# A change to a kernel

A Trainium2 kernel in Tile. Each change is traced through the code before it is run; then its result is given, and at the end why.

## The inputs

From the reference program:

~~~python
D_MODEL = 1024
BATCH = 1
SEQ = 1024
DEPTH = 1
CTX_LEN = 256
GRID_W = 64
D_CONV = 1024
CONV_W = 3
N_Q_HEADS = 8
N_KV_HEADS = 2
HEAD_DIM = 128
GROUP = N_Q_HEADS // N_KV_HEADS
ROPE_THETA = 10000.0
D_FF = 2816
Q_BLOCK = 128
EPS = 1e-6
N_MOD = 9
Q_W = N_Q_HEADS * HEAD_DIM
KV_W = N_KV_HEADS * HEAD_DIM
PIECE_WIDTHS = (D_CONV, D_CONV, D_CONV, Q_W, KV_W, KV_W, 2 * D_MODEL)
D_IN = int(sum(PIECE_WIDTHS))
SPLITS = tuple(int(s) for s in np.cumsum(PIECE_WIDTHS)[:-1])
kernel_name = "hybrid_shortconv_gqa_macaron_dit_layer"
_drawn_inputs = setup_inputs
def setup_inputs(seed: int = 0) -> dict:
    key = jax.random.key(seed)
    ks = jax.random.split(key, 24)
    def nrm(k, shape, scale):
        return jax.random.normal(k, shape, jnp.float32) * scale
    def gain(k, shape):
        return 1.0 + 0.1 * jax.random.normal(k, shape, jnp.float32)
    L = DEPTH
    return {
        "x": nrm(ks[0], (BATCH, SEQ, D_MODEL), 1.0),
        "c": nrm(ks[1], (BATCH, D_MODEL), 1.0),
        "ctx": nrm(ks[2], (BATCH, CTX_LEN, D_MODEL), 1.0),
        "c_ctx": nrm(ks[3], (D_MODEL,), 1.0),
        "w_mod": nrm(ks[4], (L, D_MODEL, N_MOD * D_MODEL), 0.5 * D_MODEL ** -0.5),
        "b_mod": nrm(ks[5], (L, N_MOD * D_MODEL), 0.02),
        "norm1_g": gain(ks[6], (L, D_MODEL)),
        "norm2_g": gain(ks[7], (L, D_MODEL)),
        "norm3_g": gain(ks[8], (L, D_MODEL)),
        "ffn1_w_in": nrm(ks[9], (L, D_MODEL, 2 * D_FF), D_MODEL ** -0.5),
        "ffn1_w_out": nrm(ks[10], (L, D_FF, D_MODEL), D_FF ** -0.5),
        "w_in": nrm(ks[11], (L, D_MODEL, D_IN), D_MODEL ** -0.5),
        "conv_w": nrm(ks[12], (L, CONV_W, D_CONV), CONV_W ** -0.5),
        "q_norm_g": gain(ks[13], (L, HEAD_DIM)),
        "k_norm_g": gain(ks[14], (L, HEAD_DIM)),
        "w_branch_conv": nrm(ks[15], (L, D_CONV, D_MODEL), D_CONV ** -0.5),
        "w_branch_attn": nrm(ks[16], (L, Q_W, D_MODEL), Q_W ** -0.5),
        "w_out": nrm(ks[17], (L, D_MODEL, D_MODEL), D_MODEL ** -0.5),
        "ffn2_w_in": nrm(ks[18], (L, D_MODEL, 2 * D_FF), D_MODEL ** -0.5),
        "ffn2_w_out": nrm(ks[19], (L, D_FF, D_MODEL), D_FF ** -0.5),
        "final_g": gain(ks[20], (D_MODEL,)),
    }
def setup_inputs(seed=0):
    import zlib
    import numpy as np
    out = dict(_drawn_inputs(seed))
    spreads = {}
    factors = {'ctx': 8.0,
     'c_ctx': 5.192,
     'b_mod': 2.722,
     'norm1_g': 3.453,
     'norm3_g': 4.015,
     'q_norm_g': 8.0,
     'k_norm_g': 8.0}
    for name, (base, spread) in spreads.items():
        noise = np.random.default_rng([zlib.crc32(name.encode()), seed]).standard_normal(out[name].shape)
        drawn = base * np.exp(spread * noise) if base else spread * noise
        out[name] = __import__('jax').numpy.asarray(drawn.astype(out[name].dtype))
    for name, factor in factors.items():
        out[name] = (out[name] * factor).astype(out[name].dtype)
    return out
~~~

## The kernel

This version passes the check below. Parts that the changes do not touch are left out, as marked.

~~~python
import math
from contextlib import ExitStack
import concourse.bass as bass
import concourse.tile as tile
from concourse import mybir
from concourse._compat import with_exitstack
from concourse.masks import make_identity
F32 = mybir.dt.float32
F32R = mybir.dt.float32r
I32 = mybir.dt.int32
AF = mybir.ActivationFunctionType
ALU = mybir.AluOpType
AX = mybir.AxisListType
PSUM = bass.MemoryType.PSUM
DRAM = bass.MemoryType.DRAM
P = 128
D = 1024
KD = D // P
L = 1024
CT = 256
FF = 2816
NH = FF // P
HD = 128
# ... lines 24 to 28 left out
O_BG, O_CG, O_VC, O_Q, O_K, O_V, O_GC, O_GA = 0, 1024, 2048, 3072, 4096, 4352, 4608, 5632
C0, C1, CC = ("l", 0, 512), ("l", 512, 512), ("c", 0, CT)
A_BUFS = 38
W_BUFS = 4
AHEAD = 2
SLOT = 1024
# ... lines 35 to 61 left out
):
    nc = tc.nc
    act, dve, pool, pe, sp = nc.scalar, nc.vector, nc.gpsimd, nc.tensor, nc.sync
    const = ctx.enter_context(tc.tile_pool(name="const", bufs=1))
    apool = ctx.enter_context(tc.tile_pool(name="apool", bufs=A_BUFS))
    wpool = ctx.enter_context(tc.tile_pool(name="wpool", bufs=5))
# ... lines 68 to 70 left out
    dram = ctx.enter_context(tc.tile_pool(name="dram", bufs=1, space=DRAM))
    n_tiles = [0]
    def uniq(s):
        n_tiles[0] += 1
        return f"{s}_{n_tiles[0]}"
    def atile(name, shape=(P, SLOT), dt=F32):
        return apool.tile(list(shape), dt, tag="A", name=uniq(name))
    def ttile(name, n=512, dt=F32):
        t = tpool.tile([P, 512], dt, tag="t", name=uniq(name))
        return t[:, :n]
    def small(name, n, dt=F32):
        return spool.tile([P, n], dt, tag=f"s{n}_{name}", name=uniq(name))
    def ps_s(n=512):
        return psum.tile([P, 512], F32, tag="s", name=uniq("ps"), bufs=5)[:, :n]
    def ps_t(n=512):
        return psum.tile([P, 512], F32, tag="t", name=uniq("pt"), bufs=2)[:, :n]
    def ps_o(n=512):
        return psum.tile([P, 512], F32, tag="o", name=uniq("po"), bufs=1)[:, :n]
    strict = [False]
    def matmul(out, w, x, start, stop, pinned=False):
        inst = pe.matmul(out, w, x, start=start, stop=stop)
        if pinned or strict[0]:
# ... lines 93 to 100 stand in the diff
        if pinned or strict[0]:
            tc.keep_in_program_order(inst)
    ident = const.tile([P, P], F32, name="ident")
    make_identity(nc, ident[:])
    ones = const.tile([P, 1], F32, name="ones")
    dve.memset(ones[:], 1.0)
    ones_r = const.tile([P, 1], F32R, name="ones_r")
    act.copy(out=ones_r[:], in_=ones[:])
# ... lines 109 to 111 left out
    def load_vectors(group, rows):
        raw = ttile("vraw", P)
# ... lines 114 to 121 left out
        dst = bcol[:] if group == "b" else cols[:, n_vec[0] : n_vec[0] + r0]
# ... lines 123 to 130 left out
    modl = const.tile([P, 72], F32, name="modl")
    modc = const.tile([P, 40], F32, name="modc")
    def split(src, hi, lo, lo_eng=None, hi_eng=None):
        if hi_eng is dve:
            dve.tensor_copy(out=hi, in_=src)
        else:
            act.copy(out=hi, in_=src)
        (lo_eng or dve).tensor_sub(out=lo, in0=src, in1=hi.bitcast(F32))
    def load_w(src, shape, lo_eng=None):
        raw = wpool.tile([P, SLOT], F32, tag="raw", name=uniq("raw"), bufs=3)
# ... lines 141 to 169 stand in the diff
        dve.tensor_scalar(
            out=y[:].bitcast(I32), in0=a.bitcast(I32), scalar1=-0.5, scalar2=1597463007.0,
            op0=ALU.mult, op1=ALU.add,
        )
        for _ in range(3):
            dve.scalar_tensor_tensor(out=t[:], in0=y[:], scalar=-0.5, in1=y[:], op0=ALU.mult, op1=ALU.mult)
            dve.tensor_mul(out=t[:], in0=t[:], in1=a)
            dve.scalar_tensor_tensor(out=y[:], in0=t[:], scalar=1.5, in1=y[:], op0=ALU.add, op1=ALU.mult)
        return y
    def rstd_cols(accs, n, dim):
        nt = n // P
        pss = ps_t(nt)
        for j in range(nt):
            for i, acc in enumerate(accs):
                matmul(
                    pss[:, j : j + 1], acc[:, j * P : (j + 1) * P], ones[:], start=(i == 0),
                    stop=(i == len(accs) - 1), pinned=True,
                )
        a = small("rs_a", nt)
        dve.tensor_scalar(out=a[:], in0=pss, scalar1=dim * EPS, scalar2=None, op0=ALU.add)
        return rsqrt_cols(a[:], nt)
    def bcast(y, n):
        pr = ps_t(n)
# ... lines 193 to 217 stand in the diff
                        )
                yield
            parts = []
            for acc in accs:
# ... lines 222 to 228 stand in the diff
                matmul(pm[:1], ones_r[:], ah, start=True, stop=False, pinned=True)
                matmul(pm[:1], ones_r[:], al, start=False, stop=True, pinned=True)
                row = ttile("mrow")
                act.copy(out=row[:1], in_=pm[:1])
                mcol = small("mcol", 4)
                for j in range(4):
                    sp.dma_start(out=mcol[:, j : j + 1], in_=row[:1, j * P : (j + 1) * P])
                c0 = m * 8 + half * 4
                dve.tensor_add(out=mod[:, c0 : c0 + 4], in0=mcol[:], in1=bcol[:, c0 : c0 + 4])
            yield
    def fetch_mod(m, half):
        raws = []
        for kk in range(KD // 2):
            raw = atile("rawm", (P, 2, 512))
            o = m * D + half * 512
            load(out=raw[:], in_=w_mod[0, kk * 256 : (kk + 1) * 256, o : o + 512].rearrange("(a p) n -> p a n", p=P))
            raws.append(raw)
        return raws
    def first_mod(m, half, raws):
        sc = silu_c[:].rearrange("p (v k) -> p k v", k=KD)
        pr = ps_s()
# ... lines 250 to 252 left out
        act.copy(out=row[:2], in_=pr[:2])
# ... lines 254 to 258 left out
        for v, mod in enumerate((modl, modc)):
            dve.tensor_add(out=mod[:, c0 : c0 + 4], in0=pv2[:, v], in1=bcol[:, c0 : c0 + 4])
    def norm_gain(name, m, gname):
        g = {}
        for s, mod in (("l", modl), ("c", modc)):
            if s == "c" and m >= 5:
                continue
            t = const.tile([P, 8], F32, name=f"{name}_{s}")
            dve.tensor_scalar(
                out=t[:], in0=mod[:, (m + 1) * 8 : (m + 2) * 8], scalar1=1.0, scalar2=math.sqrt(D),
                op0=ALU.add, op1=ALU.mult,
            )
            o = voff[gname]
            dve.tensor_mul(out=t[:], in0=t[:], in1=cols[:, o : o + 8])
            g[s] = t
        return g
    def half_gate(name, m):
        g = {}
        for s, mod in (("l", modl), ("c", modc)):
            if s == "c" and m >= 5:
                continue
            t = const.tile([P, 8], F32, name=f"{name}_{s}")
# ... lines 281 to 295 stand in the diff
        for k in range(KD):
            sq = (acc, acc2)[k] if k < 2 else ttile("sq", n)
            act.activation(out=sq, in_=xs(k, ch), func=AF.Square)
            if k >= 2:
                a, eng = ((acc, dve), (acc2, pool))[k % 2]
                eng.tensor_add(out=a, in0=a, in1=sq)
        dve.tensor_add(out=acc, in0=acc, in1=acc2)
        return acc
    def modulated_norm(xs, hh, hl, ch, gain, mod, m):
        s, o, n = ch
        acc = sum_squares(xs, ch)
        yield
        y = rstd_cols([acc], n, D)
        yield
        pr = bcast(y, n)
        for k in range(KD):
            if k == KD // 2:
                yield
            t = ttile("nt", n)
            dve.tensor_mul(out=t, in0=xs(k, ch), in1=pr)
            dve.tensor_scalar(
                out=t, in0=t, scalar1=gain[s][:, k : k + 1], scalar2=mod[s][:, m * 8 + k : m * 8 + k + 1],
                op0=ALU.mult, op1=ALU.add,
            )
            split(t, hh(k, ch), hl(k, ch), dve if k % 3 == 0 else pool)
        yield
    mods = {"l": modl, "c": modc}
    def run(steps, n=None):
        if n is None:
            for _ in steps:
                pass
# ... lines 327 to 406 stand in the diff
            self.r[i][k] = t
        def modulated(self, out, k, ch, pr):
            dve.tensor_mul(out=out, in0=self.xs(k, ch), in1=pr)
            act.activation(
# ... lines 411 to 433 stand in the diff
            sq = self.acc[0] if d == 0 else ttile("sq")
            act.activation(out=sq, in_=self.xs(d, C1), func=AF.Square)
            if d == KD - 1:
                self.acc.append(sq)
            elif d:
                dve.tensor_add(out=self.acc[0], in0=self.acc[0], in1=sq)
        def norm1(self):
            y = rstd_cols(self.acc, 512, D)
            yield
            pr = bcast(y, 512)
            yield
            for k in range(4):
                f = self.h0[k]
                t22 = ttile("h22")
                if self.plain:
                    self.r[0][k] = atile("h12", (P, 2, 512))
                    t12 = self.r[0][k][:, 0]
                else:
                    t12 = ttile("h12")
                self.modulated(t12, k, C1, pr)
                self.modulated(t22, k + 4, C1, pr)
                self.keep(3, k, t22)
                t1, t2 = ttile("nt"), ttile("nt")
                t3 = ttile("nt")
                pool.tensor_sub(out=t1, in0=t12, in1=f[:, 0])
                dve.tensor_sub(out=t3, in0=t22, in1=t12)
                self.keep(7, k, t3)
                dve.tensor_sub(out=t2, in0=t22, in1=t1)
                self.keep(5, k, t1, pool)
                self.keep(6, k, t2)
                dve.tensor_sub(out=t2, in0=t2, in1=f[:, 1])
                self.keep(4, k, t2, pool)
                yield
        def part_second(self, k):
            t = self.r[0][k]
            h = atile("r0", (P, 2, 512), F32R)
            split(t[:, 0], h[:, 0], h[:, 1])
            self.r[0][k] = h
# ... lines 472 to 519 stand in the diff
            act.copy(out=u, in_=self.product(1))
# ... lines 521 to 528 stand in the diff
                run(norm, 1)
# ... lines 530 to 541 stand in the diff
            p5 = self.product(5)
            dve.tensor_add(out=v, in0=v, in1=p5)
            dve.tensor_add(out=u, in0=u, in1=p5)
            dve.tensor_add(out=u, in0=u, in1=self.product(3))
            return u, v
        def ffn(self, w_o, gate, last_chunks, after):
            def hidden(a, b, j, ch):
                if j % 2 == 0:
                    t = atile("hid", (P, 2, 512), F32R)
                    g = t[:, 0], t[:, 1]
                else:
                    g = ttile("gh", dt=F32R), ttile("gl", dt=F32R)
                act.activation(out=a, in_=a, func=AF.Silu)
                dve.tensor_mul(out=a, in0=a, in1=b)
# ... lines 556 to 562 stand in the diff
                for j in js:
                    u, c = self.next_first()
# ... lines 565 to 577 stand in the diff
                    s, o, n = ch
                    full = (C0, C1)[o // 512]
                    a = o - full[1]
                    for dt in range(KD):
                        po = ps_s(n)
                        c = (dt % 4) * P
                        terms = []
                        for j in (2 * pr, 2 * pr + 1):
                            wt = ws[j, dt // 4]
                            gh, gl = hid[j, full]
                            terms.append((wt[:, 0, c : c + P], wt[:, 1, c : c + P], gh[:, a : a + n], gl[:, a : a + n]))
                        mm3(po, terms)
                        dve.scalar_tensor_tensor(
                            out=xs(dt, ch), in0=po, scalar=gate[:, dt : dt + 1], in1=xs(dt, ch),
                            op0=ALU.mult, op1=ALU.add,
# ... lines 593 to 599 stand in the diff
        toks = []
        for j in range(n // P):
            t = atile("xtok")
            load(out=t[:], in_=src[o + j * P : o + (j + 1) * P, :])
# ... lines 604 to 615 stand in the diff
    load_vectors("b", [("b", b_mod[0])])
    first_mod(1, 0, fetch_mod(1, 0))
# ... lines 618 to 653 stand in the diff
            run(norm1, 1)
        elif t == 3:
            run(turnc)
            load_vectors(1, [
                ("g2", norm2_g[0]), ("g3", norm3_g[0]), ("gf", final_g), ("qg", q_norm_g[0]),
# ... lines 659 to 713 stand in the diff
        a1, b1 = mix.third(u, v)
        return (C0, a0, b0), (C1, a1, b1)
    def gate(dst, j, ch, g):
        act.activation(out=g, in_=g, func=AF.Sigmoid)
        sp.dma_start(out=dst[j, :, ch[1] : ch[1] + 512], in_=g)
    for i in range(KD):
        u = atile("u")
        for ch, cg, vc in mixed():
            dve.tensor_mul(out=u[:, ch[1] : ch[1] + 512], in0=cg, in1=vc)
        run(normc2, 1)
        for ch, bg, gc in mixed():
# ... lines 725 to 728 left out
            for j in (0, 2):
                a, b = max(o, 1 - j), min(o + 512, L + 1 - j)
                ya = y[:, a - o : b - o]
                dve.scalar_tensor_tensor(
                    out=ya, in0=u[:, a + j - 1 : b + j - 1], scalar=col(f"w{j}", i), in1=ya, op0=ALU.mult, op1=ALU.add
                )
            dve.tensor_mul(out=y, in0=y, in1=bg)
            sp.dma_start(out=yd[i, :, o : o + 512], in_=y)
        if i % 2:
            for ch, g0, g1 in mixed():
                gate(gad, i - 1, ch, g0)
                gate(gad, i, ch, g1)
# ... lines 741 to 749 stand in the diff
            for h in range(2)
        ]
    def proj_256(ps, w, ch, o):
        mm3(ps, [
            (h_hi(k, ch)[:, o : o + P], h_lo(k, ch)[:, o : o + P], w[k // 4][0][:, k % 4], w[k // 4][1][:, k % 4])
# ... lines 755 to 765 left out
        ch = CC if kt < 2 else C0 if kt < 6 else C1
# ... lines 767 to 772 left out
        sp.dma_start(out=rope_t[i][:], in_=rope[i])
# ... lines 774 to 778 left out
    def heads2(w, ch, g, dst):
# ... lines 780 to 782 left out
        for b in range(nt // 2):
            ps = ps_s()
# ... lines 785 to 820 left out
        for h in range(2):
            pt = ps_t(n)
            for j in range(nt):
                src = xt[j // 2][:, (j % 2) * 256 + h * HD : (j % 2) * 256 + (h + 1) * HD]
# ... lines 825 to 833 left out
        for ch in (C0, C1):
# ... lines 835 to 845 left out
    before = iter(())
# ... lines 847 to 850 left out
        before = h
# ... lines 852 to 854 left out
    for ch in (C0, C1):
# ... lines 856 to 862 left out
        for ch in (C0, C1):
# ... lines 864 to 878 left out
    class Unit:
        def __init__(self, hd, ch):
            self.hd, self.ch, self.g = hd, ch, hd // (NQ // NKV)
        def begin(self):
            o = self.ch[1]
            self.qs = wpool.tile([P, 2, 512], F32R, tag="wl", name=uniq("qs"), bufs=W_BUFS)
            split(q_f[self.hd][:, o : o + 512], self.qs[:, 0], self.qs[:, 1])
            self.pc = atile("pc", (P, 4, CT))
# ... lines 887 to 899 left out
                pl = wpool.tile([P, SLOT], F32, tag="raw", name=uniq("pl"), bufs=3)
# ... lines 901 to 913 left out
        def turn(self, kt):
            pt = ps_t()
            for qt in range(4):
                src = self.pc[:, qt, kt * P : (kt + 1) * P] if kt < 2 else self.pl[qt][:, (kt - 2) * P : (kt - 1) * P]
                transpose(pt[:, qt * P : (qt + 1) * P], src)
            pts = wpool.tile([P, 2, 512], F32R, tag="wh", name=uniq("pts"), bufs=W_BUFS)
            split(pt, pts[:, 0], pts[:, 1])
            return pts
        def values(self, kt, pts):
            if kt == 0:
                self.po = ps_o()
            po = self.po
# ... lines 926 to 929 left out
        def output(self):
# ... lines 931 to 934 left out
            pr = ps_t()
# ... lines 936 to 941 left out
        def second(self):
            turned = {}
            for kt in range(10 + AHEAD):
                if kt < 10:
                    turned[kt] = self.turn(kt)
                if kt >= AHEAD:
                    self.values(kt - AHEAD, turned.pop(kt - AHEAD))
                yield
            self.output()
# ... lines 951 to 953 left out
    def merge(j, ch):
# ... lines 955 to 958 left out
        sp.dma_start(out=ga, in_=gad[j, :, o : o + 512])
        sp.dma_start(out=z, in_=zd[j, :, o : o + 512])
        ps = ps_s()
# ... lines 962 to 973 left out
    for u in units[1:]:
        before = units[units.index(u) - 1].second()
# ... lines 976 to 979 left out
        run(before)
    before = units[-1].second()
    run(before, 4)
    merge(0, C0)
    run(before, 4)
    merge(1, C0)
    run(before)
    for j in range(KD):
# ... lines 988 to 1006 stand in the diff
            ])
            dve.scalar_tensor_tensor(
                out=xs(d, ch), in0=ps, scalar=modl[:, 40 + d : 41 + d], in1=xs(d, ch), op0=ALU.mult, op1=ALU.add
            )
            if ch == C1:
                fast.square(d)
# ... lines 1013 to 1020 left out
    def final(ch):
        s, o, n = ch
        acc = sum_squares(xs, ch)
# ... lines 1024 to 1030 left out
        for j in range(n // P):
            ot = atile("ot")
            for half in range(2):
                pt = ps_s()
# ... lines 1035 to 1042 left out
    last_chunks = (C0, ("l", 512, 256), ("l", 768, 256))
# ... lines 1044 to 1070 left out
def kernel(**inputs):
# ... lines 1072 to 1078 left out
    for name in _INS:
        a = _np.ascontiguousarray(inputs[name])
        arrays[f"in_{name}_dram"] = a
        args.append(nc.dram_tensor(f"in_{name}_dram", a.shape, _mybir.dt.from_np(a.dtype), kind="ExternalInput").ap())
    a = _rope_tables()
    arrays["in_rope_dram"] = a
    args.append(nc.dram_tensor("in_rope_dram", a.shape, _mybir.dt.from_np(a.dtype), kind="ExternalInput").ap())
    for i, (shape, dtype) in enumerate(_OUTS):
        dt = _mybir.dt.from_np(_np.dtype(dtype))
        args.append(nc.dram_tensor(f"out_{i}_dram", shape, dt, kind="ExternalOutput").ap())
# ... lines 1089 to 1093 left out
~~~

## The check

Each version is built for the chip and then run in the instruction-level simulator with its race detector on. The run must end, and the outputs must be finite and agree with the reference within bounds. A version can fail by a data race, a semaphore race, a deadlock, NaN or inf, wrong values, a read of memory that it has not written, or a refusal by the build. The simulator fills memory that was never written with NaN and refuses most reads of bytes that still belong to an earlier tile. Tile gives a tile its slot at its first write; tiles of one tag take their slots in the order in which the code first writes them, while other ready work may be reordered; a deadlock over slots is found when the kernel is built.

## Change 1, to the kernel above

~~~diff
--- before.py
+++ after.py
@@ -93,8 +93,7 @@
             tc.keep_in_program_order(inst)
     def load(out, in_):
         inst = sp.dma_start(out=out, in_=in_)
-        if strict[0]:
-            tc.keep_in_program_order(inst)
+        tc.keep_in_program_order(inst)
     def transpose(out, in_, pinned=False):
         n = in_.shape[0]
         inst = pe.transpose(out, in_, ident[:n, :n])
@@ -141,29 +140,19 @@
         hi = wpool.tile([P, SLOT], F32R, tag="wh", name=uniq("wh"), bufs=W_BUFS)
         lo = wpool.tile([P, SLOT], F32R, tag="wl", name=uniq("wl"), bufs=W_BUFS)
         a, b = shape
-        load(out=raw[:].rearrange("p (a b) -> p a b", a=a), in_=src)
-        split(raw[:], hi[:], lo[:], lo_eng)
-        v = lambda t: t[:].rearrange("p (a b) -> p a b", a=a)
+        n = a * b
+        v = lambda t: t[:, :n].rearrange("p (a b) -> p a b", a=a)
+        load(out=v(raw), in_=src)
+        split(raw[:, :n], hi[:, :n], lo[:, :n], lo_eng)
         return v(hi), v(lo)
     def load_cols(w, o, lo_eng=None):
         return load_w(w[:, o : o + P].rearrange("(k p) n -> p k n", p=P), (KD, P), lo_eng)
-    def load_rows(w, r, lo_eng=None):
-        return load_w(w[r : r + P, :].rearrange("p (k n) -> p k n", n=P), (KD, P), lo_eng)
     def mm3(ps, terms, k0=0, k1=None):
         last = len(terms) - 1
         for i, (wh, wl, xh, xl) in list(enumerate(terms))[k0:k1]:
             matmul(ps, wh, xh, start=(i == 0), stop=False)
             matmul(ps, wh, xl, start=False, stop=False)
             matmul(ps, wl, xh, start=False, stop=(i == last))
-    def mm3_together(groups, tick):
-        half = len(groups[0][1]) // 2
-        for k in range(half):
-            for ps, terms in groups:
-                mm3(ps, terms, k, k + 1)
-            tick()
-        for ps, terms in groups:
-            mm3(ps, terms, half)
-            tick()
     def rsqrt_cols(a, n):
         y = small("rs_y", n)
         t = small("rs_t", n)
@@ -193,25 +182,18 @@
         for j in range(n // P):
             transpose(pr[:, j * P : (j + 1) * P], y[:, j : j + 1].to_broadcast([P, P]), pinned=True)
         return pr
-    def later_mod(m, raws=None):
+    def later_mod(m):
         nv = 2 if m < 5 else 1
         for half in range(2):
             accs = [ttile(f"macc{v}") for v in range(nv)]
             o = m * D + half * 512
             for k in range(KD):
-                if raws is not None:
-                    raw = raws[half][k // 2][:, k % 2]
-                else:
-                    raw = ttile("rawm")
-                    load(out=raw, in_=w_mod[0, k * P : (k + 1) * P, o : o + 512])
+                raw = ttile("rawm")
+                load(out=raw, in_=w_mod[0, k * P : (k + 1) * P, o : o + 512])
                 for v in range(nv):
                     s = silu_c[:, v * 8 + k : v * 8 + k + 1]
                     if k == 0:
                         dve.tensor_scalar(out=accs[v], in0=raw, scalar1=s, scalar2=None, op0=ALU.mult)
-                    elif m == 2 and v == 1:
-                        t = ttile("mprod")
-                        act.activation(out=t, in_=raw, func=AF.Copy, scale=s)
-                        pool.tensor_add(out=accs[v], in0=accs[v], in1=t)
                     else:
                         dve.scalar_tensor_tensor(
                             out=accs[v], in0=raw, scalar=s, in1=accs[v], op0=ALU.mult, op1=ALU.add
@@ -222,7 +204,7 @@
                 ah, al = ttile("acch", dt=F32R), ttile("accl", dt=F32R)
                 split(acc, ah, al)
                 parts.append((ah, al))
-            for _ in range(3 if m == 2 else 6):
+            for _ in range(6):
                 yield
             for (ah, al), mod in zip(parts, (modl, modc)):
                 pm = ps_t()
@@ -281,15 +263,22 @@
             dve.tensor_scalar(out=t[:], in0=mod[:, m * 8 : (m + 1) * 8], scalar1=0.5, scalar2=None, op0=ALU.mult)
             g[s] = t
         return g
-    class Stream:
-        def __init__(self, name, dt, n_lat=KD, ctx_too=True):
-            self.lat = [atile(f"{name}l{k}", dt=dt) for k in range(n_lat)]
-            self.ctx = [atile(f"{name}c{k}", dt=dt) for k in range(2)] if ctx_too else None
+    class Latents:
+        def __init__(self, name):
+            self.name, self.t = name, {}
+        def pair(self, k, i):
+            if (k, i) not in self.t:
+                self.t[k, i] = atile(self.name, (P, 2, 512))
+            return self.t[k, i]
         def __call__(self, k, ch):
             s, o, n = ch
-            if s == "l":
-                return self.lat[k][:, o : o + n]
-            return self.ctx[k // 4][:, (k % 4) * CT : (k % 4 + 1) * CT]
+            a = o % 512
+            return self.pair(k % 4, o // 512)[:, k // 4, a : a + n]
+    class Context:
+        def __init__(self, name, dt=F32):
+            self.t = [atile(name, (P, 4, CT), dt) for _ in range(2)]
+        def __call__(self, k, ch=CC):
+            return self.t[k // 4][:, k % 4]
     def sum_squares(xs, ch):
         n = ch[2]
         acc, acc2 = ttile("sq_acc", n), ttile("sq_acc2", n)
@@ -327,80 +316,22 @@
         else:
             for _ in range(n):
                 next(steps, None)
-    def ffn(xs, hh, hl, w_i, w_o, gate, chunks, tick, last_chunks=None, after=lambda ch, d: None, ws0=None):
-        for pr in range(NH // 2):
-            js = (2 * pr, 2 * pr + 1)
-            hid, ws, slots = {}, {}, {}
-            def terms(j, i, ch):
-                wh, wl = ws[j][i]
-                return [(wh[:, k], wl[:, k], hh(k, ch), hl(k, ch)) for k in range(KD)]
-            def hidden(j, ch, pa, pb):
-                n = ch[2]
-                if n == CT:
-                    if "c" not in slots:
-                        slots["c"] = atile("hidc", (P, 4, CT), F32R)
-                    g = slots["c"][:, 2 * (j % 2) : 2 * (j % 2) + 2]
-                else:
-                    g = atile("hid", (P, 2, 512), F32R)[:]
-                hid[j, ch] = g
-                sa = ttile("sa", n)
-                act.activation(out=sa, in_=pa, func=AF.Silu)
-                dve.tensor_mul(out=sa, in0=sa, in1=pb)
-                split(sa, g[:, 0], g[:, 1])
-            def products(j, ch):
-                pa, pb = ps_s(ch[2]), ps_s(ch[2])
-                mm3(pa, terms(j, 0, ch))
-                tick(pr)
-                mm3(pb, terms(j, 1, ch))
-                hidden(j, ch, pa, pb)
-                tick(pr)
-            def weights(j):
-                ws[j] = load_cols(w_i, j * P), load_cols(w_i, FF + j * P)
-            if pr == 0:
-                ws.update(ws0 or {})
-                for j in js:
-                    if j not in ws:
-                        weights(j)
-                for ch in chunks:
-                    if ch == C0:
-                        pab = [ps_s() for _ in range(4)]
-                        mm3_together([(pab[i], terms(js[i // 2], i % 2, ch)) for i in range(4)], lambda: tick(0))
-                        for i, j in enumerate(js):
-                            hidden(j, ch, pab[2 * i], pab[2 * i + 1])
-                    else:
-                        for j in js:
-                            products(j, ch)
-            else:
-                for j in js:
-                    weights(j)
-                    for ch in chunks:
-                        products(j, ch)
-            wo = [load_rows(w_o, j * P) for j in js]
-            for ch in chunks if pr < NH // 2 - 1 or last_chunks is None else last_chunks:
-                s, o, n = ch
-                full = ch if s == "c" else (C0, C1)[o // 512]
-                a = o - full[1]
-                for d in range(KD):
-                    po = ps_s(n)
-                    mm3(po, [
-                        (
-                            wo[i][0][:, d], wo[i][1][:, d],
-                            hid[j, full][:, 0, a : a + n], hid[j, full][:, 1, a : a + n],
-                        )
-                        for i, j in enumerate(js)
-                    ])
-                    dve.scalar_tensor_tensor(
-                        out=xs(d, ch), in0=po, scalar=gate[s][:, d : d + 1], in1=xs(d, ch),
-                        op0=ALU.mult, op1=ALU.add,
-                    )
-                    if pr == NH // 2 - 1:
-                        after(ch, d)
+    def out_pieces(w, js):
+        ws = {}
+        for j in js:
+            t = wpool.tile([P, SLOT], F32, tag="raw", name=uniq("raw"), bufs=3)
+            load(t[:], w[j * P : (j + 1) * P, :])
+            for half in range(2):
+                wt = wpool.tile([P, 2, 512], F32R, tag="wh", name=uniq("wo"), bufs=W_BUFS)
+                split(t[:, half * 512 : (half + 1) * 512], wt[:, 0], wt[:, 1])
+                ws[j, half] = wt
+        return ws
     class Winograd:
-        FIRST = 3
-        def __init__(self, xs, gain, mod, m, pairs, plain=False):
+        def __init__(self, xs, gain, mod, m, pairs, plain=False, ahead=3, with_side=False):
             self.xs, self.gain, self.mod, self.m, self.plain = xs, gain, mod, m, plain
             self.r = {i: [None] * 4 for i in range(8)}
-            self.source, self.ahead = self.lefts(pairs), []
+            self.n_ahead, self.side, self.started, self.n_left = ahead, None, [], 0
+            self.source, self.ready = self.lefts(pairs, with_side), []
         def keep(self, i, k, src, lo_eng=None):
             t = atile(f"r{i}", (P, 2, 512), F32R)
             split(src, t[:, 0], t[:, 1], lo_eng)
@@ -411,23 +342,19 @@
                 out=out, in_=out, func=AF.Identity, scale=self.gain[:, k : k + 1],
                 bias=self.mod[:, self.m * 8 + k : self.m * 8 + k + 1],
             )
-        def norm0(self):
+        def norm0(self, in_place=False):
             acc = sum_squares(self.xs, C0)
             yield
             y = rstd_cols([acc], 512, D)
             yield
             pr = bcast(y, 512)
-            self.h0 = []
-            for k in range(4):
-                f = atile("h0", (P, 2, 512))
-                self.h0.append(f)
-                for i in range(2):
-                    self.modulated(f[:, i], k + 4 * i, C0, pr)
-                self.keep(1, k, f[:, 0])
-                self.keep(2, k, f[:, 1], pool)
-                if k == 1:
-                    yield
-            yield
+            self.h0 = [self.xs.pair(k, 0) if in_place else atile("h0", (P, 2, 512)) for k in range(4)]
+            for i in range(2):
+                for k in range(4):
+                    h = self.h0[k][:, i]
+                    self.modulated(h, k + 4 * i, C0, pr)
+                    self.keep(1 + i, k, h, pool if i else None)
+                yield
         def square(self, d):
             if d == 0:
                 self.acc = [ttile("sq_acc")]
@@ -472,48 +399,61 @@
         def parts(self, k, ch):
             t = self.r[(1, 2, 0, 3)[2 * (ch == C1) + k // 4]][k % 4]
             return t[:, 0], t[:, 1]
-        def lefts(self, pairs):
+        def lefts(self, pairs, with_side):
             def cols(src):
                 t = wpool.tile([P, SLOT], F32, tag="raw", name=uniq("raw"), bufs=3)
                 load(t[:].rearrange("p (k n) -> p k n", n=P), src.rearrange("(k p) n -> p k n", p=P))
                 return t[:, :512], t[:, 512:]
             def parts(src):
-                t = wpool.tile([P, 2, 512], F32R, tag="wl", name=uniq("wl"), bufs=W_BUFS)
+                tag = "wh" if 4 <= self.n_left < 2 * self.n_ahead - 2 else "wl"
+                self.n_left += 1
+                t = wpool.tile([P, 2, 512], F32R, tag=tag, name=uniq(tag), bufs=W_BUFS)
                 split(src, t[:, 0], t[:, 1])
                 return t
-            def rest(a, b):
+            def rest(a, b, side):
                 s1, s2, s3 = ttile("s1"), ttile("s2"), ttile("s3")
                 pool.tensor_add(out=s1, in0=b[0], in1=b[1])
                 pool.tensor_sub(out=s2, in0=s1, in1=a[0])
                 yield parts(s2)
                 pool.tensor_sub(out=s3, in0=a[0], in1=b[0])
                 yield parts(s3)
+                if side:
+                    yield parts(b[0])
                 yield parts(b[1])
                 yield parts(s1)
                 pool.tensor_sub(out=s2, in0=a[1], in1=s2)
                 yield parts(s2)
-            for a, _ in pairs[: self.FIRST]:
+            n = self.n_ahead
+            for a, _ in pairs[:n]:
                 yield from map(parts, cols(a))
             for j, (wa, wb) in enumerate(pairs):
                 a, b = cols(wa), cols(wb)
-                if j >= self.FIRST:
+                if j >= n:
                     yield from map(parts, a)
-                yield from rest(a, b)
+                yield from rest(a, b, with_side and j >= n)
+                if with_side and j < n:
+                    yield from map(parts, a + b)
         def prefetch(self, n):
-            while len(self.ahead) < n:
+            while len(self.ready) < n:
                 w = next(self.source, None)
                 if w is None:
                     break
-                self.ahead.append(w)
+                self.ready.append(w)
+        def left(self):
+            self.prefetch(4)
+            return self.ready.pop(0)
+        def terms(self, ps, w, i, k):
+            r = self.r[i][k]
+            wh, wl = (w[:, v, k * P : (k + 1) * P] for v in range(2))
+            matmul(ps, wh, r[:, 0], start=k == 0, stop=False)
+            matmul(ps, wh, r[:, 1], start=False, stop=False)
+            matmul(ps, wl, r[:, 0], start=False, stop=k == 3)
         def product(self, i):
-            self.prefetch(4)
-            w, ps = self.ahead.pop(0), ps_s()
+            w, ps = self.left(), ps_s()
             for k in range(4):
-                r = self.r[i][k]
-                wh, wl = (w[:, v, k * P : (k + 1) * P] for v in range(2))
-                matmul(ps, wh, r[:, 0], start=k == 0, stop=False)
-                matmul(ps, wh, r[:, 1], start=False, stop=False)
-                matmul(ps, wl, r[:, 0], start=False, stop=k == 3)
+                self.terms(ps, w, i, k)
+            if self.side:
+                self.side(i, w)
             return ps
         def first(self):
             u, c = ttile("u"), ttile("c")
@@ -521,8 +461,7 @@
             dve.tensor_add(out=c, in0=u, in1=self.product(2))
             return u, c
         def start(self, norm):
-            self.started = []
-            for _ in range(self.FIRST):
+            for _ in range(self.n_ahead):
                 t = wpool.tile([P, 2, 512], F32, tag="wh", name=uniq("uc"), bufs=W_BUFS)
                 u, c = t[:, 0], t[:, 1]
                 act.copy(out=u, in_=self.product(1))
@@ -530,12 +469,31 @@
                 dve.tensor_add(out=c, in0=u, in1=self.product(2))
                 self.started.append((u, c))
             run(norm)
+        def start_together(self, tick):
+            n = self.n_ahead
+            self.prefetch(2 * n)
+            ws = [self.ready.pop(0) for _ in range(2 * n)]
+            ps, uc = [ps_s() for _ in range(n)], [atile("uc", (P, 2, 512)) for _ in range(n)]
+            for k in range(4):
+                for j in range(n):
+                    self.terms(ps[j], ws[2 * j], 1, k)
+                tick()
+            for j in range(n):
+                act.copy(out=uc[j][:, 0], in_=ps[j])
+                p2 = ps_s()
+                for k in range(4):
+                    self.terms(p2, ws[2 * j + 1], 2, k)
+                dve.tensor_add(out=uc[j][:, 1], in0=uc[j][:, 0], in1=p2)
+                self.started.append((uc[j][:, 0], uc[j][:, 1]))
+                tick()
         def next_first(self):
             return self.started.pop(0) if self.started else self.first()
         def second(self, u):
             v, b = ttile("v"), ttile("b")
             dve.tensor_add(out=u, in0=u, in1=self.product(6))
             dve.tensor_add(out=v, in0=u, in1=self.product(7))
+            if self.side:
+                self.side(0, self.left())
             dve.tensor_sub(out=b, in0=v, in1=self.product(4))
             return v, b
         def third(self, u, v):
@@ -556,7 +514,7 @@
                 split(a, *g)
                 hid[j, ch] = g
             for pr in range(NH // 2):
-                hid, ws = {}, {}
+                hid = {}
                 js = (2 * pr, 2 * pr + 1)
                 if pr == 0:
                     self.start(self.norm1())
@@ -565,13 +523,7 @@
                     v, b = self.second(u)
                     hidden(c, b, j, C0)
                     hidden(*self.third(u, v), j, C1)
-                for j in (2 * pr, 2 * pr + 1):
-                    t = wpool.tile([P, SLOT], F32, tag="raw", name=uniq("raw"), bufs=3)
-                    load(t[:], w_o[j * P : (j + 1) * P, :])
-                    for half in range(2):
-                        wt = wpool.tile([P, 2, 512], F32R, tag="wh", name=uniq("wo"), bufs=W_BUFS)
-                        split(t[:, half * 512 : (half + 1) * 512], wt[:, 0], wt[:, 1])
-                        ws[j, half] = wt
+                ws = out_pieces(w_o, js)
                 if pr < NH // 2 - 1:
                     self.prefetch(3)
                 for ch in (C0, C1) if pr < NH // 2 - 1 else last_chunks:
@@ -593,7 +545,7 @@
                         )
                         if pr == NH // 2 - 1:
                             after(ch, dt)
-    xs = Stream("x", F32)
+    xs, xc = Latents("x"), Context("xc")
     def fetch_tokens(ch):
         s, o, n = ch
         src = x[0] if s == "l" else ctxt[0]
@@ -604,12 +556,12 @@
             toks.append(t)
         return toks
     def turn_tokens(ch, toks, on_act=False):
-        n = ch[2]
+        s, o, n = ch
         for k in range(KD):
             pt = (ps_o if k % 2 else ps_t)(n)
             for j, t in enumerate(toks):
                 transpose(pt[:, j * P : (j + 1) * P], t[:, k * P : (k + 1) * P])
-            (act.copy if on_act or k % 2 else dve.tensor_copy)(out=xs(k, ch), in_=pt)
+            (act.copy if on_act or k % 2 else dve.tensor_copy)(out=(xc if s == "c" else xs)(k, ch), in_=pt)
             if k % 2:
                 yield
     strict[0] = True
@@ -618,36 +570,48 @@
     t0 = fetch_tokens(C0)
     raws = fetch_mod(1, 1)
     run(turn_tokens(C0, t0))
-    h_hi, h_lo = Stream("h1h", F32R), Stream("h1l", F32R)
+    def column_pairs(w, offsets):
+        return [tuple(w[:, o : o + P] for o in ab) for ab in offsets]
+    ffn_offsets = [(j * P, FF + j * P) for j in range(NH)]
+    half1 = Winograd(xs, None, modl, 0, column_pairs(ffn1_w_in[0], ffn_offsets), ahead=4, with_side=True)
     gain1 = {}
-    norm0, norm1, normc = (modulated_norm(xs, h_hi, h_lo, ch, gain1, mods, 0) for ch in (C0, C1, CC))
+    norm0, norm1 = half1.norm0(), half1.norm1()
     run(norm0, 1)
     first_mod(1, 1, raws)
     gain1.update(norm_gain("gain1", 0, "g1"))
-    w0 = {0: (load_cols(ffn1_w_in[0], 0), load_cols(ffn1_w_in[0], FF))}
+    half1.gain = gain1["l"]
+    half1.prefetch(4)
     run(norm0, 1)
     first_mod(0, 0, fetch_mod(0, 0))
     t1 = fetch_tokens(C1)
-    w0[1] = load_cols(ffn1_w_in[0], P, pool), load_cols(ffn1_w_in[0], FF + P, pool)
+    half1.prefetch(8)
     raws = fetch_mod(0, 1)
     tx = fetch_tokens(CC)
-    raws2 = []
     run(norm0, 1)
     run(turn_tokens(C1, t1, True))
     turnc = turn_tokens(CC, tx)
-    gate1 = {}
+    hc_hi, hc_lo = [], []
+    normc = modulated_norm(xc, lambda k, ch: hc_hi[0](k), lambda k, ch: hc_lo[0](k), CC, gain1, mods, 0)
+    xd = dram.tile([KD, P, L], F32, name="xd")
+    cxd = dram.tile([2, P, 4 * CT], F32, name="cxd")
+    hd = dram.tile([NH, P, L], F32, name="hd")
+    zd = dram.tile([KD, P, L], F32, name="zd")
+    yd = dram.tile([KD, P, L], F32, name="yd")
+    gcd = dram.tile([KD, P, L], F32, name="gcd")
+    gad = dram.tile([KD, P, L], F32, name="gad")
     def all_later_mods():
-        yield from later_mod(2, raws2)
-        gate1.update(half_gate("gate1", 2))
-        for m in range(3, 9):
+        for m in range(2, 9):
             yield from later_mod(m)
-    steps, ticks = all_later_mods(), [0]
-    def tick1(pr):
+    def put(ch):
+        for k in range(KD):
+            sp.dma_start(out=xd[k, :, ch[1] : ch[1] + 512], in_=xs(k, ch))
+    ticks, steps = [0], all_later_mods()
+    def tick1():
         ticks[0] += 1
         t = ticks[0]
         if t == 1:
-            raws2.append(fetch_mod(2, 0))
-            run(norm1, 1)
+            for d in range(KD):
+                half1.square(d)
         elif t == 2:
             first_mod(0, 1, raws)
             run(norm0)
@@ -659,55 +623,148 @@
                 ("kg", k_norm_g[0]), ("w0", conv_w[0, 0]), ("w1", conv_w[0, 1]), ("w2", conv_w[0, 2]),
             ])
         elif t == 4:
+            run(norm1, 1)
+        elif t == 5:
+            put(C0)
             run(norm1)
-            raws2.append(fetch_mod(2, 1))
-        elif t == 6:
-            run(normc, 1)
-        elif t == 9:
-            run(normc, 1)
-        elif t == 10:
+            put(C1)
+            for i in range(2):
+                sp.dma_start(out=cxd[i], in_=xc.t[i][:].rearrange("p a b -> p (a b)"))
+    half1.start_together(tick1)
+    strict[0] = False
+    run(normc, 2)
+    c_acc = []
+    hid_c = {}
+    def side(j):
+        pc = ps_o()
+        def do(i, w):
+            if i not in (0, 1, 2, 4):
+                return
+            dst, k0 = pc[:, :CT] if i in (1, 2) else pc[:, CT:], 4 * (i in (2, 4))
+            for k in range(4):
+                wh, wl = (w[:, v, k * P : (k + 1) * P] for v in range(2))
+                xh, xl = hc_hi[0](k0 + k), hc_lo[0](k0 + k)
+                matmul(dst, wh, xh, start=k0 + k == 0, stop=False)
+                matmul(dst, wh, xl, start=False, stop=False)
+                matmul(dst, wl, xh, start=False, stop=k0 + k == 7)
+            if i == 4:
+                if j % 2 == 0:
+                    hid_c[j // 2] = atile("hidc", (P, 4, CT), F32R)
+                g = hid_c[j // 2]
+                sa = ttile("sa", CT)
+                act.activation(out=sa, in_=pc[:, :CT], func=AF.Silu)
+                dve.tensor_mul(out=sa, in0=sa, in1=pc[:, CT:])
+                split(sa, g[:, 2 * (j % 2)], g[:, 2 * (j % 2) + 1])
+        return do
+    def spill(a, b, j, ch):
+        act.activation(out=a, in_=a, func=AF.Silu)
+        dve.tensor_mul(out=a, in0=a, in1=b)
+        sp.dma_start(out=hd[j, :, ch[1] : ch[1] + 512], in_=a)
+    for j in range(NH):
+        late = bool(half1.started)
+        half1.side = None if late else side(j)
+        u, c = half1.next_first()
+        v, b = half1.second(u)
+        spill(c, b, j, C0)
+        spill(*half1.third(u, v), j, C1)
+        if j == 0:
+            hc_hi.append(Context("h1ch", F32R))
+            hc_lo.append(Context("h1cl", F32R))
             run(normc)
-        if t >= 5:
-            run(steps, 1 + t % 2 if pr else 2 if t < 11 else 4 if t < 14 else 1)
-        if t == 10:
-            strict[0] = False
-    gain2 = {}
+        if late:
+            do = side(j)
+            for i in (1, 2, 0, 4):
+                do(i, half1.left())
+        if j >= 2:
+            run(steps, 9)
+        if j % 2:
+            ws = out_pieces(ffn1_w_out[0], (j - 1, j))
+            if j < NH - 1:
+                half1.prefetch(3)
+            if j == 1:
+                c_acc.append(Context("cacc"))
+            g = hid_c.pop(j // 2)
+            for d in range(0, KD, 2):
+                po = ps_s()
+                for e in range(2):
+                    cc = ((d + e) % 4) * P
+                    mm3(po[:, e * CT : (e + 1) * CT], [
+                        (ws[i, d // 4][:, 0, cc : cc + P], ws[i, d // 4][:, 1, cc : cc + P], g[:, 2 * (i % 2)], g[:, 2 * (i % 2) + 1])
+                        for i in (j - 1, j)
+                    ])
+                acc = c_acc[0].t[d // 4][:, d % 4 : d % 4 + 2].rearrange("p a b -> p (a b)")
+                if j == 1:
+                    act.copy(out=acc, in_=po)
+                else:
+                    dve.tensor_add(out=acc, in0=acc, in1=po)
+    gate1 = half_gate("gate1", 2)
+    for d in range(0, KD, 2):
+        t = ttile("cx")
+        src = cxd[d // 4, :, (d % 4) * CT : (d % 4 + 2) * CT]
+        sp.dma_start(out=t, in_=src)
+        for e in range(2):
+            te = t[:, e * CT : (e + 1) * CT]
+            dve.scalar_tensor_tensor(
+                out=te, in0=c_acc[0](d + e), scalar=gate1["c"][:, d + e : d + e + 1], in1=te, op0=ALU.mult, op1=ALU.add
+            )
+        sp.dma_start(out=src, in_=t)
     wi = w_in[0]
-    mix_pairs = []
+    mix_offsets = []
     for i in range(KD):
-        mix_pairs += [(O_CG + i * P, O_VC + i * P), (O_BG + i * P, O_GC + i * P)]
+        mix_offsets += [(O_CG + i * P, O_VC + i * P), (O_BG + i * P, O_GC + i * P)]
         if i % 2:
-            mix_pairs.append((O_GA + (i - 1) * P, O_GA + i * P))
-    mix = Winograd(xs, None, modl, 3, [tuple(wi[:, o : o + P] for o in ab) for ab in mix_pairs], plain=True)
-    h_ctx = [[atile("h2c", dt=F32R) for _ in range(2)] for _ in range(2)]
-    xd = dram.tile([KD, P, L], F32, name="xd")
-    zd = dram.tile([KD, P, L], F32, name="zd")
-    yd = dram.tile([KD, P, L], F32, name="yd")
-    gcd = dram.tile([KD, P, L], F32, name="gcd")
-    gad = dram.tile([KD, P, L], F32, name="gad")
-    def ctx_part(i):
-        return lambda k, ch: h_ctx[i][k // 4][:, (k % 4) * CT : (k % 4 + 1) * CT]
-    norms2 = mix.norm0()
-    normc2 = modulated_norm(xs, ctx_part(0), ctx_part(1), CC, gain2, mods, 3)
-    def after1(ch, d):
-        if ch == C1:
-            if d == 0:
-                run(steps)
-                gain2.update(norm_gain("gain2", 3, "g2"))
-                mix.gain = gain2["l"]
-            mix.square(d)
-            sp.dma_start(out=xd[d], in_=xs.lat[d][:])
-            if d in (1, 2):
-                run(norms2, 1)
-            if d == 3:
-                run(norms2)
-        if ch == CC and d == 0:
-            after1.n1 = mix.norm1()
-            mix.prefetch(4)
-        if ch == CC and d in (1, 5):
-            run(after1.n1, 1)
-    ffn(xs, h_hi, h_lo, ffn1_w_in[0], ffn1_w_out[0], gate1, (C0, C1, CC), tick1, after=after1, ws0=w0)
-    mix.start(after1.n1)
+            mix_offsets.append((O_GA + (i - 1) * P, O_GA + i * P))
+    xs = Latents("x1")
+    mix = Winograd(xs, None, modl, 3, column_pairs(wi, mix_offsets), plain=True)
+    norms2, norm1, gain2 = mix.norm0(in_place=True), mix.norm1(), {}
+    for ch in (C0, C1):
+        o = ch[1]
+        for k in range(KD):
+            sp.dma_start(out=xs(k, ch), in_=xd[k, :, o : o + 512])
+        hs = []
+        for j in range(NH):
+            raw, h = ttile("hraw"), atile("hid", (P, 2, 512), F32R)
+            sp.dma_start(out=raw, in_=hd[j, :, o : o + 512])
+            split(raw, h[:, 0], h[:, 1])
+            hs.append(h)
+        n_done = 0
+        for ds in ((0, 1, 2), (3, 4, 5), (6, 7)):
+            ps = {d: ps_s() for d in ds}
+            for j0, j1 in ((0, 8), (8, 16), (16, NH)):
+                for d in ds:
+                    wh, wl = load_w(
+                        ffn1_w_out[0][j0 * P : j1 * P, d * P : (d + 1) * P].rearrange("(k p) n -> p k n", p=P),
+                        (j1 - j0, P),
+                    )
+                    for j in range(j0, j1):
+                        w, v = wh[:, j - j0], wl[:, j - j0]
+                        matmul(ps[d], w, hs[j][:, 0], start=j == 0, stop=False)
+                        matmul(ps[d], w, hs[j][:, 1], start=False, stop=False)
+                        matmul(ps[d], v, hs[j][:, 0], start=False, stop=j == NH - 1)
+                    n_done += 1
+                    if ch == C0:
+                        run(steps, 4)
+                    elif n_done == 1:
+                        run(steps)
+                        gain2.update(norm_gain("gain2", 3, "g2"))
+                        mix.gain = gain2["l"]
+                    elif n_done in (2, 4, 6, 8):
+                        run(norms2, 1)
+            for d in ds:
+                dve.scalar_tensor_tensor(
+                    out=xs(d, ch), in0=ps[d], scalar=gate1["l"][:, d : d + 1], in1=xs(d, ch),
+                    op0=ALU.mult, op1=ALU.add,
+                )
+                sp.dma_start(out=xd[d, :, o : o + 512], in_=xs(d, ch))
+                if ch == C1:
+                    mix.square(d)
+    mix.prefetch(4)
+    mix.start(norm1)
+    h_ctx = Context("h2ch", F32R), Context("h2cl", F32R)
+    xc = Context("xc2")
+    for i in range(2):
+        sp.dma_start(out=xc.t[i][:].rearrange("p a b -> p (a b)"), in_=cxd[i])
+    normc2 = modulated_norm(xc, h_ctx[0], h_ctx[1], CC, gain2, mods, 3)
     def mixed():
         u, a0 = mix.next_first()
         v, b0 = mix.second(u)
@@ -741,9 +798,9 @@
     for k in range(4):
         mix.part_second(k)
     def h_hi(k, ch):
-        return ctx_part(0)(k, ch) if ch == CC else mix.parts(k, ch)[0]
+        return h_ctx[0](k) if ch == CC else mix.parts(k, ch)[0]
     def h_lo(k, ch):
-        return ctx_part(1)(k, ch) if ch == CC else mix.parts(k, ch)[1]
+        return h_ctx[1](k) if ch == CC else mix.parts(k, ch)[1]
     def load_256(o):
         return [
             load_w(wi[h * 512 : (h + 1) * 512, o : o + 256].rearrange("(k p) n -> p k n", p=P), (4, 256))
@@ -988,19 +1045,16 @@
         for ch in (C0, C1):
             if (j, ch) not in ((0, C0), (1, C0)):
                 merge(j, ch)
-    xs = Stream("x2", F32, ctx_too=False)
+    xs = Latents("x2")
     gain3 = norm_gain("gain3", 6, "g3")
     gate3 = half_gate("gate3", 8)
-    fast = Winograd(xs, gain3["l"], modl, 6, [
-        tuple(ffn2_w_in[0][:, o : o + P] for o in (j * P, FF + j * P)) for j in range(NH)
-    ])
+    fast = Winograd(xs, gain3["l"], modl, 6, column_pairs(ffn2_w_in[0], ffn_offsets))
     first = fast.norm0()
     for ch in (C0, C1):
         o = ch[1]
         for d in range(KD):
             w = load_cols(w_out[0], d * P)
-            if ch == C0:
-                load(xs.lat[d][:], xd[d])
+            load(xs(d, ch), xd[d, :, o : o + 512])
             ps = ps_s()
             mm3(ps, [
                 (w[0][:, k], w[1][:, k], m_hi[k][:, o : o + 512], m_lo[k][:, o : o + 512]) for k in range(KD)
~~~

### Trace

1. The hunks, in order.
 - `load`: every sync-queue load is now kept in program order.
 - `load_w` takes shapes narrower than 1024; `load_rows` and `mm3_together` go.
 - `later_mod(m)`: always loads `rawm` itself; the pool branch for m == 2 goes.
 - `Stream` gives way to `Latents` (8 lazy tag-A tiles `[P, 2, 512]`) and `Context` (2 tag-A tiles).
 - `ffn` goes; `out_pieces` uses tags `raw` and `wh`.
 - `Winograd`: `ahead`, `with_side`, `n_left`; `parts` picks tag `wh` or `wl`; new `left`, `terms`, `start_together`.
 - `norm0(in_place)`; `second` consumes an extra left with a side.
 - FFN 1 becomes `half1`, with ticks, DRAM tiles `hd`, `xd`, `cxd`, `side`, `spill`, and a second pass over `hd`.
 - Mix, context and last FFN use the new classes.

2. `load_w`. For (8, P), n = 1024 as before. For (22 - 16, P) = (6, 128), n = 768: load, split and views all use `[:, :768]`. Are unwritten columns read? No, `v` views end at n. This closes.

3. `Latents`. For k = 5, ch = C1: `pair(1, 1)[:, 1, 0:512]`; for k = 0, C0: `pair(0, 0)[:, 0, 0:512]`. For `("l", 768, 256)`, o // 512 = 1 and a = 256. All in bounds. In `norm0`, non-in-place `h0` tiles are 4 of tag A; in place they are `pair(k, 0)`, whose halves hold k and k + 4, exactly the ones `modulated(h, k + 4 * i, ...)` writes. Each reads its own element as it writes, through a multiply with `in0=self.xs(k, ch)` and the same output. That is elementwise with equal access patterns and closes.

4. Which lefts does `half1` make at the start? It has `ahead=4`, so the first loop of `lefts` is `for a, _ in pairs[:4]: yield from map(parts, cols(a))`, 2 parts per pair, 8 in all. `half1.prefetch(4)` draws numbers 0 to 3, `half1.prefetch(8)` draws 4 to 7, and `start_together` asks for `2 * n` = 8, already present.

5. Tags of those eight. `tag = "wh" if 4 <= self.n_left < 2 * self.n_ahead - 2 else "wl"`, with the bound 2 * 4 - 2 = 6.
 - n_left 0, 1, 2, 3: `wl`.
 - n_left 4, 5: `wh`.
 - n_left 6, 7: `wl`.
 Both tags have `bufs=W_BUFS` = 4. Thus `wl` is asked for six tiles and `wh` for two. For an object with `ahead=3` the bound is 4, so every left is `wl`.

6. When do `wl` slots come free? `ws = [self.ready.pop(0) for _ in range(2 * n)]` gives ws[i] = left i. The first loop is `for k in range(4): for j in range(n): self.terms(ps[j], ws[2 * j], 1, k)`.
 - k = 0: j = 0 reads ws[0], j = 1 ws[2], j = 2 ws[4], j = 3 ws[6].
 - k = 3: the last reads of ws[0] and ws[2].
 - Second loop: j = 0 reads ws[1], j = 1 reads ws[3].
 The four `wl` slots belong to ws[0], ws[1], ws[2], ws[3], which are written first. No printed earlier use of `wl` holds or lends a slot: the old `load_cols` calls before this point are removed.

7. Can ws[6] get a slot before its read? Its first write, the `act.copy` in `split`, needs one of ws[0] to ws[3] to be released. The earliest release is after ws[0]'s k = 3 matmuls.

8. Could the tensor queue run ahead to those, past the k = 0, j = 3 matmul that waits for ws[6]? Reordering of ready work would allow it, as the PSUM groups are separate. But `matmul` does `if pinned or strict[0]: tc.keep_in_program_order(inst)`, `strict[0] = True` is set before the first `first_mod`, and `strict[0] = False` comes only after `half1.start_together(tick1)`. Every matmul of that loop is pinned. The Trainium skill's TensorE page also says that matmuls start and complete in program order; only weight loads are pulled ahead, and the weight load of ws[6] needs its data as well.

9. The cycle is therefore: matmul (k=0, j=3) waits for the split of left 6; the split waits for a `wl` slot; the slot waits for the k = 3 matmul of ws[0] (or a later one for ws[1], ws[2], ws[3]); that matmul stands behind (k=0, j=3). No timing changes this.

10. Is another tile of the loop to blame or to help? `ps` takes 4 of the 5 banks of tag `s`; `p2` takes the fifth, so PSUM fits. `uc` is first written after the k loop. The `raw` tiles of pairs 0 to 3 need 3 slots in rotation; the fourth waits for the splits of pair 0, which can run. Left 7 is in the same state as left 6, but is read only later. Only `wl` blocks.

11. Remaining places, briefly. Tag A after `norm1`: without `plain`, products 1 to 7 are used, so 28 tiles, plus 3 `uc`, 2 `xc`, 4 `hc` and 1 `hidc` make 38, equal to `A_BUFS`. The left-out helper lines decide whether more are held; this sum shows no excess.

12. Side order. For a late j, `rest(..., False)` gives five lefts for products 6, 7, 4, 5, 3, then `a + b` gives a0, a1, b0, b1 for `for i in (1, 2, 0, 4)`. For j >= 4, `second` draws an extra left b[0] between 7 and 4; generation is s2, s3, b[0], b[1]. These match. `pc` starts its second group's `start` in the same bank only after the first group's stop at i = 2, since i = 0 follows; the first group's data stays. This closes.

13. DRAM. `hd` is written by `spill` and read in the second pass; `xd` is written by `put`, read into `x1`, rewritten and read at the end. Tile tracks these tiles' accesses. No unwritten name is read.

14. Weighing. The slot cycle of steps 5 to 9 arises on every schedule, comes before any output, and is of the kind found while the kernel is built. Nothing else found fails sooner. The forecast is a deadlock over the `wl` slots in `start_together`.

Verdict before the run: it deadlocks (chance of passing: 5 in 100).

### Result

The version deadlocked.

~~~text
DeadlockException: Deadlock detected!
Tile wl_70_324 (needed by I-325, InstTensorCopy from kernel.py::136) is waiting for a slot of tag 'wl' of pool 'wpool' (bufs=4); all of that tag's slots are held by wl_46_247, wl_47_250, wl_49_255, wl_50_258.
If the tiles on a line above must be live at the same time, raise bufs= for their tag or give some of them another tag.
  line 1143, in kernel: with _tile.TileContext(nc) as tc:
~~~

## Trying a fix

Steps 5 to 9 hold: wl_46_247, wl_47_250, wl_49_255 and wl_50_258 are lefts 0 to 3, and wl_70_324, wanted by I-325, is likely left 6. Lefts 6 and 7 must use `wh`; objects with `ahead=3` must stay on `wl`, because their `start` fills `wh` with `uc`.

~~~diff
--- before.py
+++ after.py
@@ -406,5 +406,5 @@
                 return t[:, :512], t[:, 512:]
             def parts(src):
-                tag = "wh" if 4 <= self.n_left < 2 * self.n_ahead - 2 else "wl"
+                tag = "wh" if self.n_ahead > 3 and 4 <= self.n_left < 2 * self.n_ahead else "wl"
                 self.n_left += 1
                 t = wpool.tile([P, 2, 512], F32R, tag=tag, name=uniq(tag), bufs=W_BUFS)
~~~

Lefts 0 to 3 fill the four `wl` slots and lefts 4 to 7 the four `wh` slots, so every first-round matmul has its operand. `out_pieces` asks for `wh` only after `start_together` has used them. Objects with `ahead=3` keep their tags. The remaining risk is a hidden fault: tag A comes to exactly 38 tiles, and all loads are now in program order. Chance of passing: 80 in 100.

The patched version passed the check.

The pass confirms that four `wl` and four `wh` tiles serve `start_together`. The patch cures the fault, adds no order and gives up nothing of the change; the patched version was not run on a chip. "must use `wh`" is too strong: the message also offers raising `bufs=`. "must stay on `wl`" was not tested, and `start` "fills" three of four `wh` slots. "all loads" leaves out direct `sp.dma_start` calls.

## Why change 1 failed

A slot goes back only after its tile's last reader. Pinned matmuls keep those readers behind any earlier matmul that waits, so the interleaved round needs all its operands, `ws[0]`, `ws[2]`, `ws[4]` and `ws[6]`, resident at once. `ws[4]` is on `wh`; the other three share `wl` with `ws[1]` and `ws[3]`, which are written before `ws[6]` and read only after the round. That makes five tiles for four slots.

Before the change, `w0` held four `load_cols` results: four high tiles on `wh` and four low tiles on `wl`. `mm3_together` interleaved exactly these, so each tag was full and neither was asked for a fifth tile before the code had come to the end of that round.

On a chip. The build stops while the instructions are being ordered, so no program exists and nothing reaches a chip.

The trace in hindsight. Steps 5 to 9 decided it and hold: six lefts on `wl`, the interleaved reads `ws[2 * j]`, and the pinned matmuls. The message agrees with steps 7 and 10 that the tag that blocks is `wl`, not `raw`, PSUM or tag `A`. The tag `A` sum of step 11 is 28 + 3 + 2 + 4 + 1 = 38, with three `uc` pairs left once j = 0 has used the first of four. It leaves out the two printed `cacc` tiles; they are first written at j = 1, after the last read of the two `xc` tiles that the sum counts, so they do not raise it. Whether still more tiles are held rested on left-out helper lines. Step 1 is too wide in saying that every sync-queue load is kept in program order: only those made through `load` are, and the new direct `sp.dma_start` reads of `xd`, `hd` and `cxd` are not. Neither slip bears on the deadlock. The build stopped before steps 11 to 13 could be tried on the failing version; the patched version shares those lines and passed. The trace named no second fault, and none showed.

To carry over. When a loop that is kept in program order is changed to interleave several prefetched weight tiles, count per tag the tiles it needs before any slot's last reader, together with the tiles written earlier that are read only later, using the real values of the tag-choosing condition, and compare with `bufs`.
